# A change to a kernel

A Trainium2 kernel in raw Bass. Each change is traced through the code before it is run; then its result is given, and at the end why.

## The inputs

From the reference program:

~~~python
D_MODEL = 2048
BATCH = 1
SEQ = 256
DEPTH = 2
CHUNK = 64
Q_BLOCK = 128
FOX_HEAD_DIM = 128
FOX_HEADS = D_MODEL // (2 * FOX_HEAD_DIM)
FOX_WIDTH = FOX_HEADS * FOX_HEAD_DIM
CONV_CHANNELS = D_MODEL - FOX_WIDTH
CONV_WIDTH = 31
IN0_WIDTH = 3 * FOX_WIDTH + FOX_HEADS + 2 * CONV_CHANNELS
GDN_HEAD_DIM = 128
GDN_QK_HEADS = D_MODEL // GDN_HEAD_DIM
GDN_V_HEADS = 2 * GDN_QK_HEADS
GDN_QK_WIDTH = GDN_QK_HEADS * GDN_HEAD_DIM
GDN_V_WIDTH = GDN_V_HEADS * GDN_HEAD_DIM
GDN_QKV_WIDTH = 2 * GDN_QK_WIDTH + GDN_V_WIDTH
SHORT_CONV = 4
IN1_WIDTH = GDN_QKV_WIDTH + GDN_V_WIDTH + 2 * GDN_V_HEADS
D_FF = -(-8 * D_MODEL // (3 * 256)) * 256
N_EVEN = (DEPTH + 1) // 2
N_ODD = DEPTH // 2
NORM_EPS = 1e-6
kernel_name = "hybrid_fox_conformer_gdn_trunk"
~~~

The reference program's inputs, by name, type and shape:

~~~text
x: float32 [1, 256, 2048]
norm_mix0: float32 [1, 2048]
w_in0: float32 [1, 2048, 5128]
fgate_bias0: float32 [1, 8]
conv_w0: float32 [1, 31, 1024]
conv_b0: float32 [1, 1024]
conv_ln_g0: float32 [1, 1024]
conv_ln_b0: float32 [1, 1024]
w_out0: float32 [1, 2048, 2048]
norm_mix1: float32 [1, 2048]
w_in1: float32 [1, 2048, 12352]
short_conv1: float32 [1, 4, 8192]
a_log1: float32 [1, 32]
dt_bias1: float32 [1, 32]
o_norm1: float32 [1, 128]
w_out1: float32 [1, 4096, 2048]
norm_ffn: float32 [2, 2048]
w_gate: float32 [2, 2048, 5632]
w_up: float32 [2, 2048, 5632]
w_down: float32 [2, 5632, 2048]
final_norm: float32 [2048]
~~~

## The kernel

This version passes the check below. Parts that the changes do not touch are left out, as marked.

~~~python
import math
from contextlib import ExitStack
import concourse.bass as bass
from concourse import mybir
F32 = mybir.dt.float32
F32R = mybir.dt.float32r
BF16 = mybir.dt.bfloat16
ALU = mybir.AluOpType
ACT = mybir.ActivationFunctionType
AX = mybir.AxisListType
P = 128
T = 256
TT = T // P
D = 2048
KT = D // P
GW = 512
GM = GW // P
NCH = 4
# ... lines 19 to 22 left out
CT = 8
# ... lines 24 to 27 left out
SETS = 4
SQ = QK_HEADS // SETS
SV = V_HEADS // SETS
# ... lines 31 to 36 left out
class Group:
    def __init__(self, w, col, rhs, kind, kc=4, row=0, step=0, at=0, norm=None):
        self.w, self.col, self.rhs, self.kind = w, col, rhs, kind
        self.kc, self.row, self.step, self.at, self.norm = kc, row, step, at, norm
class Segment:
# ... lines 42 to 48 stand in the diff
    def __init__(self, s, i, b):
        self.s, self.i, self.b, self.g = s, i, b, s.groups[b]
        self.G = s.first + len(s.groups) * i + b
# ... lines 52 to 59 stand in the diff
    @property
    def silu(self):
        return self.count(self.s.silu, self.s.silu_of)
    @property
    def starts(self):
        return isinstance(self.i, int) and self.i == 0 and self.b == 0
def plan():
    def ffn(layer, norm):
# ... lines 68 to 72 left out
        def down(p, final=None):
            kc = 4 if p < 2 else 3
# ... lines 75 to 90 left out
    segs += [Segment("in1_first", 1, qkv(0)),
             Segment("in1", SETS - 1, z(0) + qkv(1), deltanet=True),
             Segment("in1_last", 1, z(SETS - 1) + [Group("out1", GW * n, "x", "resid", at=n) for n in range(4)],
# ... lines 94 to 104 stand in the diff
        s.resid, s.pair = resid, pair
        resid += s.n * sum(g.kind == "resid" for g in s.groups)
        if s.groups[0].kind == "gate":
            pair += s.n
    return segs
def trunk(nc, x, norm_mix0, w_in0, fgate_bias0, conv_w0, conv_b0, conv_ln_g0, conv_ln_b0, w_out0,
# ... lines 111 to 122 left out
    ctx = ExitStack()
    with ctx:
# ... lines 125 to 129 left out
        def sb(name, shape, dt=F32, at=None):
            size = 2 if dt == BF16 else 4
            for s in shape[1:]:
                size *= s
            if at is None:
                at = region((size + 31) // 32 * 32)
            return nc.alloc_sbuf_tensor_at(name, shape, dt, offset=base + at)
        base = (nc.sbuf_base + 31) // 32 * 32
        raw = sb("raw", [P, NCH, 4, GW])
        w_hi = sb("w_hi", [P, 2, 4, GW], F32R)
        w_lo = sb("w_lo", [P, 2, 4, GW], F32R)
# ... lines 141 to 143 left out
        hs = [sb(f"hs{p}", [P, KT, 2, T], F32R, at=h_at + p * 32768) for p in range(2)]
        r_at = region(KT * T * 4)
        xT = sb("xT", [P, KT, T], at=r_at)
        xn_at = region(8192)
# ... lines 148 to 154 stand in the diff
        rstd = sb("rstd", [P, T])
        ident = sb("ident", [P, P])
        ones = sb("ones", [P, P])
# ... lines 158 to 186 left out
        conv = sb("conv", [P, CT, T], at=xn_at)
# ... lines 188 to 211 left out
        gate_el = sb("gate_el", [P, 2 * TT, V_HEADS], at=slot_at[15] + 768)
        g_set = sb("g_set", [P, TT, SV])
        o_ss = sb("o_ss", [P, 2, 4])
# ... lines 215 to 231 stand in the diff
        wsm_in, wsm_hi, wsm_lo, wsm_mm = [sem(f"wsm_in{n}") for n in range(2)], sem("wsm_hi"), sem("wsm_lo"), sem("wsm_mm")
        sp_dve, sp_act = sem("sp_dve"), sem("sp_act")
        fox_pe0, fox_cp = sem("fox_pe0"), sem("fox_cp")
        glu_sig, glu_made, conv_step = sem("glu_sig"), sem("glu_made"), sem("conv_step")
        conv_start, conv_act, conv_pool = sem("conv_start"), sem("conv_act"), sem("conv_pool")
        ln_pe, ln_dve, ln_act = sem("ln_pe"), sem("ln_dve"), sem("ln_act")
        vt_pe, vt_act = sem("vt_pe"), sem("vt_act")
        fx_pe = [sem(f"fx_pe{p}") for p in range(2)]
        fx_dve = [sem(f"fx_dve{p}") for p in range(2)]
        fx_act = [sem(f"fx_act{p}") for p in range(2)]
        fx_pool = [sem(f"fx_pool{p}") for p in range(2)]
        gg_pe, gg_dve, gg_act = sem("gg_pe"), sem("gg_dve"), sem("gg_act")
        sc_step, conv_silu = sem("sc_step"), sem("conv_silu")
        l2_act, l2_pe, l2_dve, gset_ready = sem("l2_act"), sem("l2_pe"), sem("l2_dve"), sem("gset_ready")
        gd_pe = [sem(f"gd_pe{p}") for p in range(2)]
        gd_dve = [sem(f"gd_dve{p}") for p in range(2)]
        gd_act = [sem(f"gd_act{p}") for p in range(2)]
# ... lines 249 to 255 stand in the diff
            return {"x": xs, "h0": hs[0], "h1": hs[1]}[g.rhs]
        def walk(eng, visit, peel_first=True):
            before = None
            for s in segs:
                last = len(s.groups) - 1
                def round_(i, before, end):
                    for b in range(last + 1):
                        kc = s.next_kc if end and b == last else s.groups[(b + 1) % (last + 1)].kc
# ... lines 264 to 269 stand in the diff
                    round_(0, before, s.n == 1)
                if hi - lo == 1:
                    round_(lo, Place(s, lo - 1, last), lo == s.n - 1)
                elif hi > lo:
                    with eng.Fori(lo, hi) as i:
                        round_(i, Place(s, i - 1, last) if peel_first else None, False)
                if hi < s.n and s.n > lo:
                    round_(s.n - 1, Place(s, s.n - 2, last), True)
                before = Place(s, s.n - 1, last)
            return before
        def apart(pool):
            pool.sem_inc(pool_mark, 1)
        def set_of(here):
            return here.i if here.s.name == "in1" else SETS - 1
        def resid_no(here):
            return here.s.resid + (here.g.at if here.s.name == "in1_last" else here.i)
        def og_rows(j):
            return og_save[bass.ds(SV * P * j, SV * P), :].rearrange("(h p) t -> p h t", p=P)
        def rest(j, n):
            for _ in range(0 if isinstance(j, int) and j == SETS - 1 else n):
                yield
        def tick(steps, n=1):
            for _ in range(n):
                next(steps[0], None)
        def is_first(G):
            return isinstance(G, int) and G == 0
        def sync_program(sp_e):
            sp_e.dma_start(stage[:], x.rearrange("o (t p) d -> p (o t) d", p=P)).then_inc(x_in, 16)
            def load(here, before, kc):
                g, G = here.g, here.G
                w = weights[g.w]
                for c in range(NCH):
                    if not is_first(G):
                        sp_e.wait_ge(lo_ready, 8 * G + 2 * c - 6)
# ... lines 304 to 313 left out
        def pool_program(pool):
            steps = [0]
            def link(ins):
                steps[0] += 1
                ins.then_inc(const_step, 1)
                pool.wait_ge(const_step, steps[0])
# ... lines 320 to 355 left out
            for k in range(KT):
                pool.wait_ge(x_copied, k + 1)
                if k:
                    pool.wait_ge(sq_added, k)
                nc.gpsimd.tensor_tensor(sq_one[:], xT[:, k], xT[:, k], ALU.mult).then_inc(sq_made, 1)
                pool.wait_ge(sq_made, k + 1)
                nc.gpsimd.tensor_tensor(sq_acc[:], sq_acc[:], sq_one[:], ALU.add).then_inc(sq_added, 1)
            def resid_row(here, m):
                t0 = 4 * (here.g.at if here.s.name == "in1_last" else here.i)
                return xT[:, bass.ds(t0 + m, 1), :].rearrange("p a t -> p (a t)")
# ... lines 366 to 381 stand in the diff
                            nc.gpsimd.tensor_tensor(sq_one[:], row, row, ALU.mult).then_inc(sq_made, 1)
                            pool.wait_ge(sq_made, n + 1)
                            nc.gpsimd.tensor_tensor(sq_acc[:], sq_acc[:], sq_one[:], ALU.add).then_inc(sq_added, 1)
                if g.kind == "glu_gate":
                    pool.wait_ge(glu_sig, i + 1)
                    nc.gpsimd.tensor_tensor(u_pad[:, 4 * i:4 * i + 4, CONV_W - 1:], gt[:], ut[:],
                                            ALU.mult).then_inc(glu_made, 1)
# ... lines 389 to 395 stand in the diff
                    hb = hs[g.at % 2]
                    hi = hb[:, bass.ds(4 * i, 4), 0, :]
                    nc.gpsimd.tensor_copy(hi, ut[:]).then_inc(h_hi, 1)
                    pool.wait_ge(h_hi, q + 1)
                    apart(pool)
                    nc.gpsimd.tensor_tensor(hb[:, bass.ds(4 * i, 4), 1, :], ut[:], hi.bitcast(F32),
                                            ALU.subtract).then_inc(h_ready, 1)
            steps = [iter(())]
            def visit(here, before, kc):
                s, i, b, g = here.s, here.i, here.b, here.g
                if s.name == "out0" and here.starts:
                    fox_pool(pool)
                    before = None
# ... lines 409 to 412 left out
                if here.starts and g.kind == "resid" and g.norm is not None:
                    pool.wait_ge(ss_ready, g.norm)
                    pool.memset(sq_acc[:], 0.0).then_inc(sq_zeroed, 1)
                    pool.wait_ge(sq_zeroed, g.norm)
                if s.name == "down2" and s.resid < 16 and here.starts:
                    pool.wait_ge(acc_ready, 4 * s.first)
                    pool.dma_start(wsm[:], w_in1[0, :, BA_COL:BA_COL + 64]
                                   .rearrange("(k p) n -> p k n", p=P)).then_inc(wsm_in[1], 16)
                if s.deltanet:
                    if b == 0:
                        steps[0] = gdn_pool(pool, set_of(here))
                    if s.name == "in1_last" and b == 2:
                        pool.wait_ge(l2_dve, 2 * SETS)
                        pool.dma_start(qk_in[:].rearrange("p a b t -> p (a b) t"), og_rows(0)).then_inc(og_back, 16)
                    for c in range(NCH):
                        tick(steps, 6)
                        if s.name == "in1_last" and b == 2 and c == 0:
                            pool.wait_ge(og_ready, 2)
                            pool.dma_start(qk_in[:].rearrange("p a b t -> p (a b) t"), og_rows(1)).then_inc(og_back, 16)
                    if b == len(s.groups) - 1:
                        for _ in steps[0]:
                            pass
                        if s.name == "in1_last":
                            pool.dma_start(og_old[:], og_rows(2)).then_inc(og_back, 16)
            walk(pool, visit)
        def scalar_program(act):
            def split_hi(G, c, kc, h):
                act.wait_ge(raw_in[c], 16 * G + 16)
                if not (isinstance(G, int) and G == 0 and c < 2):
                    if c == 1:
                        act.wait_ge(acc_ready, 4 * G)
                    else:
# ... lines 445 to 462 stand in the diff
                    act.wait_ge(xn_ready, n + 1)
                    act_apart(act)
                    nc.scalar.activation(xs[:, bass.ds(4 * i, 4), 0, :], xn[:, 0], ACT.Copy).then_inc(xsh_ready, 1)
            def og_upper(c0, count, src):
                for c in range(c0, c0 + count):
                    k = 4 * (c % 4)
                    dst = xs if c < 4 else hs[0]
                    a = 4 * (c % 2)
                    nc.scalar.activation(dst[:, k:k + 4, 0, :], src[:, a:a + 4], ACT.Copy).then_inc(og_hi, 1)
            rows = [(norm_mix0, G_MIX0, 16), (norm_mix1, G_MIX1, 16), (norm_ffn, G_FFN0, 32),
# ... lines 473 to 489 left out
            nc.scalar.activation(vec[:], aux[0][:, 0:NVEC], ACT.Copy).then_inc(const_cp, 1)
            nc.scalar.activation(conv_w[:].rearrange("p w c -> p (w c)"), aux[1][:, 0:248], ACT.Copy).then_inc(const_cp, 1)
            nc.scalar.activation(short_w[:].rearrange("p w c -> p (w c)"), aux[2][:, 0:256], ACT.Copy).then_inc(const_cp, 1)
            nc.scalar.activation(bias[:], aux[3][:, 0:72], ACT.Copy).then_inc(const_cp, 1)
# ... lines 494 to 500 stand in the diff
                act.wait_ge(xn_ready, c + 1)
                nc.scalar.activation(xs[:, 4 * c:4 * c + 4, 0, :], xn[:, c % 2], ACT.Copy).then_inc(xsh_ready, 1)
            split_hi(0, 0, 4, 0)
            split_hi(0, 0, 4, 1)
            steps = [iter(())]
            def visit(here, before, kc):
                s, i, b, g, G = here.s, here.i, here.b, here.g, here.G
                if s.name == "out0" and here.starts:
                    post(before)
                    before = None
# ... lines 511 to 515 left out
                if s.name == "in1_last" and b == 2:
                    act.wait_ge(og_back, 16)
                    act.wait_ge(acc_ready, 4 * G)
                    og_upper(0, 2, qk_old)
                if s.name == "out1b" and here.starts:
                    for p in range(2):
                        act.wait_ge(gd_dve[p], ND * 2 * SETS)
                        act.wait_ge(gd_pe[p], NP * 2 * SETS)
                    act.wait_ge(og_back, 48)
                    og_upper(4, 2, og_old)
                    og_upper(6, 2, og)
                for c in range(NCH):
                    def split(h):
                        if c < NCH - 1:
                            split_hi(G, c + 1, g.kc, h)
                        elif kc:
                            split_hi(G + 1, 0, kc, h)
# ... lines 533 to 536 left out
                    if s.name == "in1_last" and b == 2 and c == 1:
                        act.wait_ge(og_back, 32)
# ... lines 539 to 541 left out
                    if here.starts and c == 1 and g.norm is not None and g.kind != "resid" and s.name in NORMED:
                        norm_act(act, g.norm)
                    narrow_act(act, here, c)
                    if s.name == "qkv":
                        conv_taps_act(act, 12 * i + 4 * b + c - 1)
# ... lines 547 to 553 stand in the diff
                    for _ in steps[0]:
                        pass
            walk(act, visit)
            norm_act(act, 4)
            for k in range(KT // 2):
                act.wait_ge(y_pe, k + 1)
# ... lines 560 to 575 stand in the diff
            kind = here.g.kind
# ... lines 577 to 583 stand in the diff
                for p in range(2):
                    act.wait_ge(gd_pe[p], NP * (2 * here.i + 1) + P_KT)
            dst = {"gdn_q": qk_in[:, 0], "gdn_k": qk_in[:, 1], "gdn_v0": vs[:, 0:4], "gdn_v1": vs[:, 4:8],
                   "gdn_z0": zs[:, 0:4], "gdn_z1": zs[:, 4:8]}[kind]
            src = gt if here.b in here.s.conv_of else ut
            nc.scalar.activation(dst, src[:], ACT.Silu).then_inc(conv_silu, 1)
        def norm_act(act, n):
            act.wait_ge(ss_ready, n + 1)
            nc.scalar.activation(rms[:], aux[0][:, 0:T], ACT.Sqrt, bias=eps[:, 0:1], scale=1.0 / D).then_inc(rms_ready, 1)
# ... lines 593 to 610 left out
        def small_act(act, which, n):
            act.wait_ge(wsm_in[which], 16)
            nc.scalar.activation(wsm_s[:, :, 0:n], wsm[:, :, 0:n], ACT.Copy).then_inc(wsm_hi, 1)
        def softplus_act(act, n):
            act.wait_ge(sp_dve, SPD * n + 3)
            nc.scalar.activation(sp[2][:], sp[1][:], ACT.Exp, scale=-1.0).then_inc(sp_act, 1)
            act.wait_ge(sp_dve, SPD * n + 4)
            nc.scalar.activation(sp[4][:], sp[3][:], ACT.Ln).then_inc(sp_act, 1)
        def fox_gate_act(act):
            act.wait_ge(fox_pe0, 1)
            nc.scalar.activation(ncT[:], aux[1][0:HEADS0, 0:T], ACT.Copy, scale=-math.sqrt(P)).then_inc(fox_cp, 1)
            nc.scalar.activation(cq[:].rearrange("p t h -> p (t h)"), aux[2][:, 0:16], ACT.Copy).then_inc(fox_cp, 1)
        def ln_act_steps(act):
            for h in range(HEADS0):
                if h == HEADS0 // 2:
                    act.wait_ge(ln_dve, 1)
                    nc.scalar.activation(u_sq[:], conv[:], ACT.Square).then_inc(ln_act, 1)
                act.wait_ge(vt_pe, h + 1)
                nc.scalar.activation(v_tok[:, h], aux[2 + h % 2][:, 0:T], ACT.Copy).then_inc(vt_act, 1)
            act.wait_ge(ln_pe, 2)
            nc.scalar.activation(rms[:], aux[1][:, 0:T], ACT.Sqrt, bias=eps[:, 0:1], scale=1.0 / 1024).then_inc(ln_act, 1)
# ... lines 632 to 668 left out
        def gdn_act(act, j):
# ... lines 670 to 675 left out
            for n in range(4):
                q = n < 2
                nc.scalar.activation(qk_sq[:, n // 2, 2 * (n % 2):2 * (n % 2) + 2, :].rearrange("p a t -> p (a t)"),
                                     aux[n][:], ACT.Ln, bias=eps[:, 1:2] if q else eps[:, 0:1],
                                     scale=float(P) if q else 1.0).then_inc(l2_act, 1)
# ... lines 681 to 690 left out
        def gdn_act_steps(act, j, u):
# ... lines 692 to 701 left out
            for p in range(2):
# ... lines 703 to 705 left out
                nc.scalar.activation(flat(slot[p][3][:]), aux[2 * p + 1][:], ACT.Copy).then_inc(gd_act[p], 1)
# ... lines 707 to 709 left out
            for lv in range(1, LEVELS):
                for p in range(2):
                    act.wait_ge(gd_pe[p], NP * n + P_LV(lv, 0))
                    nc.scalar.activation(flat(slot[p][2][:]), aux[2 * p][:], ACT.Copy).then_inc(gd_act[p], 1)
# ... lines 714 to 716 left out
                if lv < LEVELS - 1:
                    for p in range(2):
                        act.wait_ge(gd_pe[p], NP * n + P_LV(lv, 2))
                        nc.scalar.activation(flat(slot[p][6][:]), aux[2 * p][:], ACT.Copy).then_inc(gd_act[p], 1)
# ... lines 721 to 723 left out
            for p in range(2):
                act.wait_ge(gd_pe[p], NP * n + P_U)
                nc.scalar.activation(flat(slot[p][4][:]), aux[2 * p][:], ACT.Copy).then_inc(gd_act[p], 1)
                act.wait_ge(gd_pe[p], NP * n + P_W)
                nc.scalar.activation(flat(slot[p][5][:]), aux[2 * p + 1][:], ACT.Copy).then_inc(gd_act[p], 1)
# ... lines 729 to 731 left out
            for c in range(1, 4):
                t, r = c // 2, slice(64 * (c % 2), 64 * (c % 2) + 64)
                for p in range(2):
                    a = 2 * u + p
                    act.wait_ge(gd_dve[p], ND * n + D_VN(c))
                    for b in range(2):
                        nc.scalar.activation(slot[p][1][r, 2 * b + t, :], aux[2 * p][r, (2 + b) * P:(3 + b) * P], ACT.Copy,
                                             scale=gate_ec[r, t, bass.ds(SV * j + 2 * a + b, 1)]).then_inc(gd_act[p], 1)
# ... lines 740 to 754 left out
        def vector_program(dve):
            def split_lo(G, c, kc, h):
                dve.wait_ge(hi_ready, 8 * G + 2 * c + h + 1)
# ... lines 758 to 790 stand in the diff
                    return fox_tiles(here)
                return gt[:] if kind in ("gate", "glu_gate") else ut[:]
            def gain_split(n, i):
                for k in range(4):
                    kt = 4 * i + k
                    last = nc.vector.tensor_scalar(xn[:, 0, k],
                                                   xT[:, bass.ds(kt, 1), :].rearrange("p a t -> p (a t)"),
                                                   vec[:, bass.ds(NORM_COL[n] + kt, 1)], None, ALU.mult)
                last.then_inc(xn_ready, 1)
                dve.wait_ge(xsh_ready, 4 * n + i + 1)
                nc.vector.tensor_tensor(xs[:, bass.ds(4 * i, 4), 1, :], xn[:, 0],
# ... lines 802 to 817 stand in the diff
                    dst = xs if c < 4 else hs[0]
                    dve.wait_ge(og_hi, c + 1)
                    nc.vector.tensor_tensor(dst[:, k:k + 4, 1, :], src[:, a:a + 4], dst[:, k:k + 4, 0, :].bitcast(F32),
                                            ALU.subtract).then_inc(og_ready, 1)
            def conv_step_of(here, q):
                s = q // 2
                n0 = 4 * here.conv
                i, b = here.i, here.b - here.s.conv_of[0]
                j = i + 1 if here.s.name == "in1" else 0
                ct = (4 * j, 16 + 4 * j, 32 + 8 * j, 36 + 8 * j)[b]
# ... lines 828 to 834 stand in the diff
                        last = nc.vector.tensor_scalar(gt[:, m], ut[:, m], w, None, ALU.mult)
                    else:
                        last = nc.vector.scalar_tensor_tensor(gt[:, m, s:T], ut[:, m, 0:T - s], w, gt[:, m, s:T],
# ... lines 838 to 841 left out
            dve.wait_ge(x_copied, KT)
            for c in range(4):
                if c >= 2:
                    dve.wait_ge(xs_ready, c - 1)
# ... lines 846 to 853 left out
            split_lo(0, 0, 4, 0)
            split_lo(0, 0, 4, 1)
            steps = [iter(())]
# ... lines 857 to 863 stand in the diff
                if s.deltanet and b == 0:
                    steps[0] = gdn_dve(dve, set_of(here))
                qk_old = qk_in[:].rearrange("p a b t -> p (a b) t")
# ... lines 867 to 872 left out
                for c in range(NCH):
                    def split(h):
                        if c < NCH - 1:
                            split_lo(G, c + 1, g.kc, h)
# ... lines 877 to 882 stand in the diff
                    if c < NCH - 1 or not on:
                        split(1)
                    if s.name == "in1_last" and b == 2 and c == 1:
# ... lines 886 to 893 left out
                    if c < NCH - 1:
                        for h in range(4):
                            q = 4 * c + h - 2
                            tick(steps, 1 if on else 0)
# ... lines 898 to 920 stand in the diff
                nc.vector.tensor_tensor(sq_acc[:], sq_acc[:], one, ALU.add).then_inc(sq_added, 1)
            norm_dve(dve, 4)
            for c in range(4):
# ... lines 924 to 928 left out
        def first_lower(dve, c):
            dve.wait_ge(xsh_ready, c + 1)
            nc.vector.tensor_tensor(xs[:, 4 * c:4 * c + 4, 1, :], xn[:, c % 2],
                                    xs[:, 4 * c:4 * c + 4, 0, :].bitcast(F32), ALU.subtract).then_inc(xs_ready, 1)
        def norm_dve(dve, n):
            dve.wait_ge(rms_ready, 2 * n + 2)
            nc.vector.reciprocal(rstd[:], rms[:]).then_inc(rstd_ready, 1)
# ... lines 936 to 962 left out
        def fox_gate_dve(dve):
# ... lines 964 to 967 left out
            steps = [1]
# ... lines 969 to 1000 left out
        def gates_dve1(dve):
# ... lines 1002 to 1008 left out
            steps = [SPD + 1]
# ... lines 1010 to 1047 left out
        def conv_taps_act(act, n):
            if n == 0:
                act.wait_ge(glu_made, 2)
            for k in range(2 * n + 1, min(2 * n + 3, CONV_W)) if n >= 0 else ():
                if k > 2:
                    act.wait_ge(conv_pool, k - 2)
                for m in range(CT - CONV_DVE):
                    ct = CONV_DVE + m
                    last = nc.scalar.activation(prod[:, k % 2, m], u_pad[:, ct, k:k + T], ACT.Copy,
                                                scale=conv_w[:, k, ct:ct + 1])
# ... lines 1058 to 1138 left out
        def gdn_dve_steps(dve, j, u):
# ... lines 1140 to 1147 left out
            for p in range(2):
                dve.wait_ge(gd_pe[p], NP * n + P_KK)
                dve.wait_ge(gd_act[p], NA * n + A_DECAY)
                kk = aux[2 * p + 1][:, 0:256].rearrange("p (t i) -> p t i", t=TT)
# ... lines 1152 to 1326 left out
        def tensor_program(pe):
            mm, tr = nc.tensor.matmul, nc.tensor.transpose
            pe.wait_ge(const_in, 16 * 15)
            pe.wait_ge(const_step, N_CONST_PE)
            tr(aux[0][:, 0:NVEC], vrow[0:NVEC, 0, :], ident[0:NVEC, 0:NVEC]).then_inc(const_pe, 1)
            tr(aux[1][:, 0:124], vrow[0:124, 1, :], ident[0:124, 0:124]).then_inc(const_pe, 1)
            tr(aux[1][:, 124:248], vrow[0:124, 2, :], ident[0:124, 0:124]).then_inc(const_pe, 1)
            tr(aux[2][:, 0:128], vrow[:, 3, :], ident[:]).then_inc(const_pe, 1)
            tr(aux[2][:, 128:256], vrow[:, 4, :], ident[:]).then_inc(const_pe, 1)
            mm(aux[3][:, 0:72], ones[0:1, :], brow[:], start=True, stop=True).then_inc(const_pe, 1)
            pe.wait_ge(x_in, 16)
            for k in range(0, KT, 2):
                if k >= 8:
# ... lines 1340 to 1346 stand in the diff
                pe.wait_ge(sq_added, 16 * n + 16)
                mm(aux[0][:, 0:T], ones[:], sq_acc[:], start=True, stop=True)
                for t in range(TT):
                    last = mm(aux[0][:, T + t:T + t + 1], sq_acc[:, t * P:(t + 1) * P], ones[:, 0:1], start=True, stop=True)
                last.then_inc(ss_ready, 1)
            def narrow(which, n):
                pe.wait_ge(wsm_lo, which + 1)
                for t in range(TT):
                    o = aux[3][:, 2 * n * t:2 * n * (t + 1)]
                    for k in range(KT):
                        fr = slice(t * P, (t + 1) * P)
                        mm(o, xs[:, k, 0, fr], wsm_s[:, k, 0:2 * n], start=k == 0, stop=k == KT - 1,
                           skip_group_check=True)
                        last = mm(o[:, 0:n], xs[:, k, 1, fr], wsm_s[:, k, 0:n], start=False, stop=k == KT - 1,
                                  skip_group_check=True)
# ... lines 1362 to 1364 left out
            steps = [iter(())]
            def visit(here, before, kc_):
                s, i, b, g, G = here.s, here.i, here.b, here.g, here.G
                r = rhs_of(g)
                if s.name == "out0" and here.starts:
# ... lines 1370 to 1376 left out
                    for c in range(CT):
                        last = mm(aux[1][:, 0:T], ones[:], u_sq[:, c], start=c == 0, stop=c == CT - 1)
                    last.then_inc(ln_pe, 1)
                    fox_pe_steps(pe, mm, tr)
                if s.deltanet and b == 0:
                    steps[0] = gdn_pe(pe, mm, tr, set_of(here))
                for c in range(NCH):
                    pe.wait_ge(lo_ready, 8 * G + 2 * c + 2)
                    if s.name in NORMED and here.starts:
                        pe.wait_ge(xs_ready, 4 * g.norm + c + 1)
                    if s.name == "in1_last" and b == 2:
                        pe.wait_ge(og_ready, c + 1)
                    if s.name == "out1b":
                        pe.wait_ge(og_ready, 4 + c + 1)
                    if s.name.startswith("down"):
                        pe.wait_ge(h_ready, DOWN_NEEDS(s, g))
                    if s.name == "out0" and c == 0:
                        pe.wait_ge(ln_dve, 4)
                        for p in range(2):
                            pe.wait_ge(fx_dve[p], 5 * HEADS0 // 2)
                    for m in range(GM):
# ... lines 1398 to 1413 stand in the diff
                                elif m == GM - 1:
                                    last.then_inc(w_used, 1)
                            if s.deltanet and 4 * m + k in (2, 5, 7, 10, 12, 15):
                                tick(steps)
                    if s.name in NORMED and here.starts and c == 1:
                        norm(g.norm)
                n = G - s.first
                if s.name == "glu" and n == 0:
                    narrow(0, HEADS0)
                if s.name == "glu" and n == 1:
# ... lines 1424 to 1453 left out
            for k in range(KT // 2):
# ... lines 1455 to 1457 left out
                for t in range(TT):
                    for h in range(2):
                        last = tr(aux[(2 * k + t) % 4][:, h * P:(h + 1) * P], xT[:, 2 * k + h, t * P:(t + 1) * P], ident[:])
                last.then_inc(y_pe, 1)
        def DOWN_NEEDS(s, g):
# ... lines 1463 to 1469 stand in the diff
                    pe.wait_ge(vt_act, h - 1)
                for t in range(TT):
                    last = tr(aux[2 + h % 2][:, t * P:(t + 1) * P], vT[:, h, t * P:(t + 1) * P], ident[:])
# ... lines 1473 to 1672 left out
SPD = 12
# ... lines 1674 to 1733 left out
~~~

## The check

Each version is built for the chip and then run in the instruction-level simulator with its race detector on. The run must end, and the outputs must be finite and agree with the reference within bounds. A version can fail by a data race, a semaphore race, a deadlock, NaN or inf, wrong values, a read of memory that it has not written, or a refusal by the build. The simulator fills memory that was never written with NaN and refuses most reads of bytes that still belong to an earlier tile.

## Change 1, to the kernel above

~~~diff
--- before.py
+++ after.py
@@ -42,7 +42,6 @@
     def __init__(self, name, n, groups, deltanet=False):
         self.name, self.n, self.groups = name, n, groups
         self.deltanet = deltanet
-        self.scaled_of = [b for b, g in enumerate(groups) if g.kind != "resid"]
         self.conv_of = [b for b, g in enumerate(groups) if g.kind[:5] in ("gdn_q", "gdn_k", "gdn_v")]
         self.silu_of = [b for b, g in enumerate(groups) if g.kind.startswith("gdn")]
 class Place:
@@ -52,8 +51,10 @@
     def count(self, base, which):
         return base + len(which) * self.i + which.index(self.b)
     @property
-    def scaled(self):
-        return self.count(self.s.scaled, self.s.scaled_of)
+    def half(self):
+        n = len(self.s.groups)
+        assert isinstance(self.i, int) or n % 2 == 0
+        return (self.s.first + self.b + (n * self.i if n % 2 else 0)) % 2
     @property
     def conv(self):
         return self.count(self.s.conv, self.s.conv_of)
@@ -94,11 +95,10 @@
                      deltanet=True),
              Segment("out1b", 4, [Group("out1", 0, "h0", "resid", row=2048, step=GW, norm=3)])]
     segs += ffn(1, 3)
-    at = resid = pair = scaled = conv = silu = 0
+    at = resid = pair = conv = silu = 0
     for n, s in enumerate(segs):
-        s.first, s.scaled, s.conv, s.silu = at, scaled, conv, silu
+        s.first, s.conv, s.silu = at, conv, silu
         at += s.n * len(s.groups)
-        scaled += s.n * len(s.scaled_of)
         conv += s.n * len(s.conv_of)
         silu += s.n * len(s.silu_of)
         s.next_kc = segs[n + 1].groups[0].kc if n + 1 < len(segs) else 0
@@ -148,7 +148,6 @@
         xn = sb("xn", [P, 2, 4, T], at=xn_at)
         ut = sb("ut", [P, GM, T])
         gt = sb("gt", [P, GM, T])
-        tmp = sb("tmp", [P, 2, T])
         sq_acc = sb("sq_acc", [P, T])
         sq_one = sb("sq_one", [P, T])
         rms = sb("rms", [P, T])
@@ -215,17 +214,17 @@
         o_rs = sb("o_rs", [P, 2, 4])
         assert top[0] <= 212800, top[0]
         ctx.enter_context(nc.sbuf_tensor("arena", [P, top[0] // 4], F32))
-        acc = ctx.enter_context(nc.psum_tensor("acc", [P, GM, GW], F32))
+        acc = ctx.enter_context(nc.psum_tensor("acc", [P, 2, GM // 2, 2, T], F32))
         aux = [ctx.enter_context(nc.psum_tensor(f"aux{n}", [P, 512], F32)) for n in range(4)]
         def sem(name):
             return ctx.enter_context(nc.semaphore(name))
         raw_in = [sem(f"raw_in{n}") for n in range(NCH)]
         hi_ready, lo_ready, w_used = sem("hi_ready"), sem("lo_ready"), sem("w_used")
-        acc_ready, tmp_ready, acc_free = sem("acc_ready"), sem("tmp_ready"), sem("acc_free")
+        acc_ready, acc_free = sem("acc_ready"), sem("acc_free")
         const_in, x_in, const_step, const_pe, const_cp = (sem(n) for n in
             ("const_in", "x_in", "const_step", "const_pe", "const_cp"))
         x_trans, x_copied = sem("x_trans"), sem("x_copied")
-        resid_added, sq_made, sq_added = sem("resid_added"), sem("sq_made"), sem("sq_added")
+        sq_made, sq_added = sem("sq_made"), sem("sq_added")
         ss_ready, rms_ready, rstd_ready = sem("ss_ready"), sem("rms_ready"), sem("rstd_ready")
         xn_ready, xsh_ready, xs_ready = sem("xn_ready"), sem("xsh_ready"), sem("xs_ready")
         gate_silu, h_prod, h_hi, h_ready = sem("gate_silu"), sem("h_prod"), sem("h_hi"), sem("h_ready")
@@ -249,7 +248,7 @@
         gd_pool = [sem(f"gd_pool{p}") for p in range(2)]
         pool_mark, act_mark = sem("pool_mark"), sem("act_mark")
         fg_tmp, fox_lf = sem("fg_tmp"), sem("fox_lf")
-        og_saved, og_back, scaled = sem("og_saved"), sem("og_back"), sem("scaled")
+        og_saved, og_back = sem("og_saved"), sem("og_back")
         og_hi, og_ready, sq_zeroed = sem("og_hi"), sem("og_ready"), sem("sq_zeroed")
         y_made, y_pe, y_out, out_sent = sem("y_made"), sem("y_pe"), sem("y_out"), sem("out_sent")
         def rhs_of(g):
@@ -264,6 +263,11 @@
                         here = Place(s, i, b)
                         visit(here, before, kc)
                         before = here
+                if len(s.groups) % 2:
+                    for i in range(s.n):
+                        round_(i, before, i == s.n - 1)
+                        before = Place(s, i, last)
+                    continue
                 lo = int(peel_first or s.first == 0)
                 hi = s.n if s.next_kc == s.groups[0].kc else s.n - 1
                 if lo:
@@ -366,16 +370,10 @@
             def post(here):
                 s, i, g, G = here.s, here.i, here.g, here.G
                 if g.kind == "resid":
-                    R = resid_no(here)
-                    for m in range(GM):
-                        pool.wait_ge(acc_free, 4 * G + m + 1)
-                        apart(pool)
-                        row = resid_row(here, m)
-                        nc.gpsimd.tensor_tensor(row, row, ut[:, m], ALU.add).then_inc(resid_added, 1)
                     if g.norm is not None:
                         for m in range(GM):
                             n = 16 * g.norm + 4 * i + m
-                            pool.wait_ge(resid_added, 4 * R + m + 1)
+                            pool.wait_ge(acc_free, 2 * G + m // 2 + 1)
                             pool.wait_ge(sq_added, n)
                             apart(pool)
                             row = resid_row(here, m)
@@ -389,7 +387,7 @@
                 if g.kind == "up":
                     q = s.pair + i
                     pool.wait_ge(gate_silu, q + 1)
-                    pool.wait_ge(scaled, here.scaled + 1)
+                    pool.wait_ge(acc_free, 2 * G + 2)
                     nc.gpsimd.tensor_tensor(ut[:], gt[:], ut[:], ALU.mult).then_inc(h_prod, 1)
                     pool.wait_ge(h_prod, q + 1)
                     apart(pool)
@@ -445,18 +443,13 @@
                         act.wait_ge(w_used, 3 * G + (c - 1 if c else 0))
                 k = slice(0, 2) if h == 0 else slice(2, kc)
                 nc.scalar.activation(w_hi[:, c % 2, k], raw[:, c, k], ACT.Copy).then_inc(hi_ready, 1)
-            def sums(G, m):
-                act.wait_ge(acc_ready, 4 * G + m + 1)
-                if not (is_first(G) and m < 2):
-                    act.wait_ge(acc_free, 4 * G + m - 1)
-                nc.scalar.activation(tmp[:, m % 2], acc[:, m, T:2 * T], ACT.Copy).then_inc(tmp_ready, 1)
             def post(here):
                 s, i, g, G = here.s, here.i, here.g, here.G
                 if g.kind == "gate":
-                    act.wait_ge(scaled, here.scaled + 1)
+                    act.wait_ge(acc_free, 2 * G + 2)
                     nc.scalar.activation(gt[:], gt[:], ACT.Silu).then_inc(gate_silu, 1)
                 if g.kind == "glu_gate":
-                    act.wait_ge(scaled, here.scaled + 1)
+                    act.wait_ge(acc_free, 2 * G + 2)
                     nc.scalar.activation(gt[:], gt[:], ACT.Sigmoid).then_inc(glu_sig, 1)
                 if g.kind == "resid" and g.norm in (1, 2, 3):
                     n = 4 * g.norm + i
@@ -494,7 +487,7 @@
             for k in range(0, KT, 2):
                 act.wait_ge(x_trans, k // 2 + 1)
                 for h in range(2):
-                    nc.scalar.activation(xT[:, k + h], acc[:, (k // 2) % 4, h * T:(h + 1) * T], ACT.Copy)\
+                    nc.scalar.activation(xT[:, k + h], acc[:, (k // 4) % 2, (k // 2) % 2, h], ACT.Copy)\
                         .then_inc(x_copied, 1)
             act.wait_ge(const_step, N_CONST)
             for c in range(4):
@@ -547,7 +540,10 @@
                     if c < NCH - 1:
                         tick(steps, 4 if s.deltanet else 0)
                     else:
-                        in_turn(steps, s.deltanet, lambda m: sums(G, m), split)
+                        tick(steps, 2 if s.deltanet else 0)
+                        if s.deltanet:
+                            split(1)
+                        tick(steps, 4 if s.deltanet else 0)
                     if c == 2 and before is not None and before.g.kind.startswith("gdn"):
                         silu_act(act, before)
                 if s.deltanet and b == len(s.groups) - 1:
@@ -560,16 +556,6 @@
                 for t in range(TT):
                     nc.scalar.activation(stage[:, t, k * T:(k + 1) * T], aux[(2 * k + t) % 4][:, 0:T], ACT.Copy)\
                         .then_inc(y_out, 1)
-        def in_turn(steps, on, sum_, split):
-            for n, m in enumerate((0, None, 1, None, 2, 3)):
-                if on and n in (0, 1, 3, 4):
-                    tick(steps)
-                if m is not None:
-                    sum_(m)
-                if on and n in (2, 5):
-                    tick(steps)
-                if on and n == 1:
-                    split(1)
         def act_apart(act):
             act.sem_inc(act_mark, 1)
         def silu_act(act, here):
@@ -577,7 +563,7 @@
             if here.b in here.s.conv_of:
                 act.wait_ge(sc_step, 8 * here.conv + 8)
             else:
-                act.wait_ge(scaled, here.scaled + 1)
+                act.wait_ge(acc_free, 2 * here.G + 2)
             if here.s.name == "in1" and kind in ("gdn_q", "gdn_k"):
                 act.wait_ge(l2_dve, 2 * here.i + 2)
             if here.s.name == "in1" and kind == "gdn_v0":
@@ -758,33 +744,37 @@
                 k = slice(0, 2) if h == 0 else slice(2, kc)
                 nc.vector.tensor_tensor(w_lo[:, c % 2, k], raw[:, c, k], w_hi[:, c % 2, k].bitcast(F32),
                                         ALU.subtract).then_inc(lo_ready, 1)
-            def sums(here, m, dst):
-                dve.wait_ge(tmp_ready, 4 * here.G + m + 1)
-                nc.vector.tensor_tensor(dst, acc[:, m, 0:T], tmp[:, m % 2], ALU.add).then_inc(acc_free, 1)
+            def evict(here):
+                room(here)
+                scale = rstd[:].unsqueeze(1).to_broadcast([P, 2, T])
+                for q in range(GM // 2):
+                    dve.wait_ge(acc_ready, 4 * here.G + 2 * q + 2)
+                    if here.g.kind == "resid":
+                        t0 = 4 * (here.g.at if here.s.name == "in1_last" else here.i) + 2 * q
+                        rows = xT[:, bass.ds(t0, 2), :]
+                        nc.vector.tensor_tensor(rows, acc[:, here.half, q], rows, ALU.add).then_inc(acc_free, 1)
+                    else:
+                        nc.vector.tensor_tensor(place(here)[:, 2 * q:2 * q + 2], acc[:, here.half, q], scale, ALU.mult)\
+                            .then_inc(acc_free, 1)
             def fox_tiles(here):
                 return (qT, kT, vT)[int(here.g.kind[3])][:, 4 * here.i:4 * here.i + 4]
-            def room(here, before):
+            def room(here):
                 s, i, b, kind = here.s, here.i, here.b, here.g.kind
-                if kind == "resid":
-                    if not (isinstance(here.i, int) and resid_no(here) == 0):
-                        dve.wait_ge(resid_added, 4 * resid_no(here))
-                    if s.pair:
-                        dve.wait_ge(h_ready, s.pair)
-                    if s.name == "in1_last":
-                        dve.wait_ge(conv_silu, s.silu + 2)
-                elif kind == "gate":
+                if kind == "gate":
+                    if s.pair == 11 and here.starts:
+                        dve.wait_ge(conv_silu, 6 * SETS)
                     if not (isinstance(i, int) and i + s.pair == 0):
                         dve.wait_ge(h_prod, s.pair + i)
                 elif kind == "up":
                     if not (isinstance(i, int) and i + s.pair == 0):
                         dve.wait_ge(h_ready, s.pair + i)
-                    dve.wait_ge(resid_added, 4 * s.resid)
                 elif kind == "glu_val" and i:
                     dve.wait_ge(glu_made, i)
                 elif kind.startswith("gdn"):
-                    dve.wait_ge(resid_added, 4 * s.resid)
-                    if before is not None and before.g.kind.startswith("gdn"):
-                        dve.wait_ge(conv_silu, before.silu + 1)
+                    if s.name == "in1_first" and b == 0:
+                        dve.wait_ge(h_ready, 11)
+                    else:
+                        dve.wait_ge(conv_silu, here.silu)
             def place(here):
                 kind = here.g.kind
                 if kind.startswith("fox"):
@@ -802,16 +792,10 @@
                                         xs[:, bass.ds(4 * i, 4), 0, :].bitcast(F32), ALU.subtract).then_inc(xs_ready, 1)
             def post(here):
                 g = here.g
-                if g.kind == "resid":
-                    if g.norm in (1, 2, 3):
-                        dve.wait_ge(resid_added, 4 * resid_no(here) + 4)
-                        dve.wait_ge(xs_ready, 4 * g.norm + here.i)
-                        gain_split(g.norm, here.i)
-                    return
-                dve.wait_ge(acc_free, 4 * here.G + 4)
-                dst = place(here)
-                nc.vector.tensor_tensor(dst, dst, rstd[:].unsqueeze(1).to_broadcast([P, 4, T]), ALU.mult)\
-                    .then_inc(scaled, 1)
+                if g.kind == "resid" and g.norm in (1, 2, 3):
+                    dve.wait_ge(acc_free, 2 * here.G + 2)
+                    dve.wait_ge(xs_ready, 4 * g.norm + here.i)
+                    gain_split(g.norm, here.i)
             def og_lower(c0, count, src):
                 for c in range(c0, c0 + count):
                     k, a = 4 * (c % 4), 4 * (c % 2)
@@ -828,7 +812,7 @@
                 if s:
                     dve.wait_ge(sc_step, 2 * n0 + q - 1)
                 else:
-                    dve.wait_ge(scaled, here.scaled + 1)
+                    dve.wait_ge(acc_free, 2 * here.G + 2)
                 for m in range(2 * (q % 2), 2 * (q % 2) + 2):
                     w = short_w[:, 3 - s, bass.ds(ct + m, 1)]
                     if s == 0:
@@ -857,7 +841,7 @@
             def visit(here, before, kc):
                 s, i, b, g, G = here.s, here.i, here.b, here.g, here.G
                 if s.name == "out0" and here.starts:
-                    post(before)
+                    evict(before)
                     before = None
                     ln_dve_steps(dve)
                     fox_dve(dve)
@@ -877,6 +861,8 @@
                         elif kc:
                             split_lo(G + 1, 0, kc, h)
                     on = s.deltanet
+                    if c == 0 and before is not None:
+                        evict(before)
                     tick(steps, 1 if on and c < NCH - 1 else 0)
                     split(0)
                     tick(steps, 1 if on and c < NCH - 1 else 0)
@@ -898,23 +884,20 @@
                             if taps and 0 <= q < 8:
                                 conv_step_of(before, q)
                     else:
-                        room(here, before)
-                        dst = place(here)
-                        in_turn(steps, on, lambda m: sums(here, m, dst[:, m]), split)
+                        tick(steps, 2 if on else 0)
+                        if on:
+                            split(1)
+                        tick(steps, 4 if on else 0)
                 if s.deltanet and b == len(s.groups) - 1:
                     for _ in steps[0]:
                         pass
             here = walk(dve, visit)
-            R, i = resid_no(here), here.i
-            dve.wait_ge(sq_added, 16 * 4 + 4 * i)
-            for m in range(GM):
-                row = xT[:, 4 * i + m]
-                dve.wait_ge(acc_free, 4 * here.G + m + 1)
-                nc.vector.tensor_tensor(row, row, ut[:, m], ALU.add).then_inc(resid_added, 1)
+            evict(here)
+            i = here.i
             for m in range(GM):
                 row, n = xT[:, 4 * i + m], 16 * 4 + 4 * i + m
-                one = tmp[:, m % 2]
-                dve.wait_ge(resid_added, 4 * R + m + 1)
+                one = ut[:, m]
+                dve.wait_ge(acc_free, 2 * here.G + m // 2 + 1)
                 nc.vector.tensor_tensor(one, row, row, ALU.mult).then_inc(sq_made, 1)
                 dve.wait_ge(sq_made, n + 1)
                 dve.wait_ge(sq_added, n)
@@ -1340,7 +1323,7 @@
                     pe.wait_ge(x_copied, k - 6)
                 for h in range(2):
                     for t in range(TT):
-                        last = tr(acc[:, (k // 2) % 4, h * T + t * P:h * T + (t + 1) * P],
+                        last = tr(acc[:, (k // 4) % 2, (k // 2) % 2, h, t * P:(t + 1) * P],
                                   stage[:, t, (k + h) * P:(k + h + 1) * P], ident[:])
                 last.then_inc(x_trans, 1)
             def norm(n):
@@ -1398,16 +1381,17 @@
                         if c == 0:
                             if is_first(G):
                                 pe.wait_ge(x_copied, KT)
-                            else:
-                                pe.wait_ge(acc_free, 4 * G + m - 3)
+                            elif not (isinstance(G, int) and G == 1) and m % 2 == 0:
+                                pe.wait_ge(acc_free, 2 * G + m // 2 - 3)
                         for k in range(g.kc):
                             kk = g.kc * c + k
                             end = kk == NCH * g.kc - 1
                             cols = slice(m * P, (m + 1) * P)
-                            mm(acc[:, m, :], w_hi[:, c % 2, k, cols], r[:, kk], start=kk == 0, stop=end,
-                               skip_group_check=True)
-                            last = mm(acc[:, m, T:2 * T], w_lo[:, c % 2, k, cols], r[:, kk, 0], start=False,
-                                      stop=end, skip_group_check=True)
+                            o = acc[:, here.half, m // 2, m % 2]
+                            mm(o, w_hi[:, c % 2, k, cols], r[:, kk, 0], start=kk == 0, stop=False, skip_group_check=True)
+                            mm(o, w_hi[:, c % 2, k, cols], r[:, kk, 1], start=False, stop=False, skip_group_check=True)
+                            last = mm(o, w_lo[:, c % 2, k, cols], r[:, kk, 0], start=False, stop=end,
+                                      skip_group_check=True)
                             if k == g.kc - 1:
                                 if c == NCH - 1:
                                     last.then_inc(acc_ready, 1)
@@ -1463,7 +1447,7 @@
             layer_pairs = 0 if s.resid < 16 else 11
             return layer_pairs + min(11, 4 * (g.at + 1))
         def fox_values_pe(pe, tr, s):
-            pe.wait_ge(scaled, s.scaled)
+            pe.wait_ge(acc_free, 2 * s.first)
             pe.wait_ge(fox_cp, 2)
             for h in range(HEADS0):
                 if h >= 2:
~~~

### Trace

1. The hunks in order.
   - `scaled_of` and `scaled` go; `Place.half` is added, the parity of a group.
   - `plan` drops the `scaled` counter.
   - SBUF `tmp` goes.
   - PSUM `acc` changes from `[P, GM, GW]` to `[P, 2, GM // 2, 2, T]`; `tmp_ready`, `resid_added` and `scaled` go.
   - `walk` unrolls segments with an odd number of groups.
   - Pool: the residual add goes, and waits move to `acc_free`.
   - ACT: `sums` goes, waits move, the x-transpose copies get new `acc` indices, `in_turn` becomes ticks.
   - DVE: `sums` plus scaling becomes `evict(before)` at c == 0 of the next visit; `room` gets new waits; the tail uses `ut` as scratch.
   - PE: transposes get new indices, the `acc_free` wait becomes 2 per group, and three 256-column matmuls replace the 512-column one and the 256-column one.

2. Group parity. `half` returns `(first + b + n*i) % 2` for odd n, and drops `n*i` for even n. G is `first + n*i + b`, so both forms equal G % 2. Odd-n segments now get a Python int i from the new `walk` branch, so the assert holds. A `Place(s, i - 1, last)` made inside a `Fori` belongs to an even-n segment.

3. The `walk` branch. For a one-group segment with n = 4: i = 0..2 call `round_(i, before, False)`, where kc is the segment's own, and i = 3 passes True and takes `next_kc`. `before` is advanced each trip. Places match those of the old walk.

4. Slot reuse in PSUM: can PE overwrite a bank before DVE has read it? DVE gives two increments per group. The reader of group G-2, pair q, brings `acc_free` to 2(G-2)+q+1 = 2G+q-3. PE waits for `2 * G + m // 2 - 3` at m = 0 and m = 2. For G = 2 that is 1 and 2; for G = 10 it is 17 and 18. G = 1 uses the other half, two banks not yet used by a group; G = 0 waits `x_copied` 16, which covers the transposes. The values agree.

5. Does DVE read a bank that PE is still writing? `evict` waits for `acc_ready` of 4G + 2q + 2. Increments come at m = 0, 1, 2, 3 in c = 3, so for q = 0 both m = 0 and m = 1 are finished. PE then continues in another bank. No collision here.

6. Does deferring `evict` to the next visit form a cycle? In the visit of G, DVE waits for G-1's matmuls. Those need `lo_ready` of G-1, c = 3, which DVE issued by its c = 2 trip. ACT's matching upper parts are likewise issued a chunk ahead. For gdn groups `room` waits for `conv_silu` of `here.silu`; with `here` = G-1 that asks for the activation of G-2, which ACT issues at c == 2 of visit G-1, after the conv steps DVE issued in that same visit (q reaches 9, above 7). No cycle appears.

7. `gate` with s.pair == 11 waits for `6 * SETS` = 24 activations; the plan has 4 + 3·6 + 2 = 24. That value can be reached. `in1_first`, b = 0, waits `h_ready` 11, the pair count of layer 0, also reachable.

8. Residual rows. DVE now writes xT from `acc` plus xT and increments `acc_free`. Pool's square of row m waits `2 * G + m // 2 + 1`, the increment of the pair holding m. `gain_split` waits 2G+2. The operands are one PSUM input and one SBUF input, so the Trainium skill's page "PSUM — Partial Sum Buffer" limit of one PSUM tensor input for VectorE is kept.

9. The tail scratch `ut[:, m]`: the last user is Pool, building h from `ut`. PE waits `h_ready` before the down matmuls, and DVE's last `evict` follows `acc_ready` of those. The chain orders the overwrite.

10. The accumulation itself. The new tensor has, per partition, 2·2·2·256·4 = 8192 bytes, four banks of 2048. `acc[:, half, q]` is 2·256·4 = 2048 bytes, exactly one bank. So m = 0 takes columns 0..255 and m = 1 columns 256..511 of the same bank, on all 128 partitions. Before, each m had a bank alone: `mm(acc[:, m, :], ...)` opened all 512 columns and the lower product joined columns T..2T.

11. Are the two groups in a bank open at once? The loops are `for c in range(NCH)`, then `for m in range(GM)`, then `for k in range(g.kc)`, with `kk = g.kc * c + k` and `start=kk == 0`. For kc = 4, half 0, bank q = 0:
   - c = 0, m = 0, k = 0: `start` true, bits of the bank cleared, columns 0..255 written and set. The other matmuls up to kk = 3 accumulate.
   - c = 0, m = 1, k = 0: kk = 0 again, `start` true on columns 256..511.
   - c = 1, m = 0, kk = 4: `start=False` onto columns 0..255.

12. What does the second `start` do to m = 0? The Trainium skill's PSUM page says that a matmul with `first_mm` clears the written bits over the whole 2 KiB bank on the quadrants it writes, whichever columns it addresses, and that the data stays. It warns that a first group's next matmul then overwrites its partial sum, with no error raised. So at c = 1, kk = 4, the first w_hi matmul for m = 0 finds its bits clear and overwrites. The products of kk = 0..3 are lost. The matmuls after it find the bits set and add.

13. Could anything close this? Disjoint columns would be enough if `start` were set once per bank, on the first matmul issued there; here it is set for m = 0 and for m = 1. `skip_group_check=True` asks for the group check to be skipped. For m = 1 nothing resets the bits later (c = 1, m = 0 has `start=False`), so m = 1 keeps all 16 k tiles. m = 2 and m = 3 repeat the pattern in bank q = 1. A last group with kc = 3 loses kk = 0..2 of 12 in its even rows.

14. Size of the error. Each even m tile of every large projection, in both layers, misses a quarter of its contraction. The first group already carries this, and the values feed attention, convolution and feed-forward. They are finite, since overwritten data is a real product, so no NaN is implied.

15. The x transposes share a bank too: four `tr` calls into `acc[:, (k // 4) % 2, (k // 2) % 2, h, ...]`. Each writes its columns once and nothing accumulates, so cleared bits cost nothing. The reuse wait `x_copied >= k - 6` at k = 8 asks for the two copies of k = 0, and the bank index repeats after 8. In `norm` and `narrow` each group in a bank ends before the next opens.

16. Weighing. Semaphore counts, parity, residual order and scratch reuse all agree on the printed lines. The bits cleared by the second `start` are certain on every schedule, since PE order alone produces them. The run should reach its end with finite outputs far from the reference.

Verdict before the run: it gives wrong values (chance of passing: 4 in 100).

### Result

The version failed with a semaphore race.

~~~text
SemaphoreRace: DVE (I-11071) increments semaphore 116:sq_made from 76 to 77 and is not ordered after Pool (I-2532)'s wait for it >= 65, which can be met by Pool (I-2530) (incremented it to 65) and also by this update: on hardware the wait may pass after either.
~~~

## Trying a fix

The message: DVE raises `sq_made` from 76 to 77, unordered after Pool's wait for 65. Pool makes squares 65 to 76 for final norm rows i = 0..2; DVE makes the last four. DVE's first `sq_made` increment now follows only `evict` and an `acc_free` wait, while `dve.wait_ge(sq_added, n)` comes after it. The change deleted the earlier `dve.wait_ge(sq_added, 16 * 4 + 4 * i)`, a wait for 76. A repair must order Pool's add for square 76, hence all Pool's waits, before DVE's first square; one restored wait suffices. Separately, trace step 12 holds: the second `start` in a shared bank clears the first tile's bits. Only even m may start; odd m then overwrites through bits already clear.

~~~diff
--- before.py
+++ after.py
@@ -895,4 +895,5 @@
             evict(here)
             i = here.i
+            dve.wait_ge(sq_added, 16 * 4 + 4 * i)
             for m in range(GM):
                 row, n = xT[:, 4 * i + m], 16 * 4 + 4 * i + m
@@ -1389,5 +1390,6 @@
                             cols = slice(m * P, (m + 1) * P)
                             o = acc[:, here.half, m // 2, m % 2]
-                            mm(o, w_hi[:, c % 2, k, cols], r[:, kk, 0], start=kk == 0, stop=False, skip_group_check=True)
+                            mm(o, w_hi[:, c % 2, k, cols], r[:, kk, 0], start=kk == 0 and m % 2 == 0, stop=False,
+                               skip_group_check=True)
                             mm(o, w_hi[:, c % 2, k, cols], r[:, kk, 1], start=False, stop=False, skip_group_check=True)
                             last = mm(o, w_lo[:, c % 2, k, cols], r[:, kk, 0], start=False, stop=end,
~~~

Pool reaches `sq_added` 76 only after its last `sq_made` wait, so the restored wait orders the 77th increment, and Pool never waits on DVE's squares, so no cycle arises. In each bank the even tile starts first and clears all 512 columns; the odd tile overwrites and then adds. The `acc_free` wait at even m covers the whole bank. Remaining risk is another unordered access in the many moved waits that the first message hid. Chance of passing: 80 in 100.

The patched version passed the check.

The pass confirms that the two hunks together suffice; the patched version was not run on a chip. The restored wait cures the race by real order, and what it gives up is overlap of DVE's first tail square with Pool's last adds. The `start` hunk rests on the PSUM rule: no run tested either hunk alone, and none showed the wrong values. The shared banks and the deferred `evict` stay. The sentence that a repair must order Pool's add for square 76 before DVE's first square asks too much: it is enough for DVE's increment to be ordered after Pool's increment of `sq_made` to 76, because the increments that Pool's waits counted then all come first.

## Why change 1 failed

The message reports an increment that is not ordered after a wait it could satisfy. Such an increment races when it is also not ordered after the increments that the wait counted. DVE's first tail square was neither: its `evict` and its `acc_free` wait follow PE and DVE, not Pool's squares. Before the change, DVE waited for all of Pool's adds before it touched the semaphore.

The second rule is the PSUM page's: a `start` clears the written bits of its whole bank on the quadrants written, so groups open together there may have one `start`, on the first matmul issued.

On a chip Pool's wait could pass before its own `sq_one` product completes. Whether the sum would then read stale data is unclear: the GPSIMD page warns of different cores, while both instructions use the same partitions.

The trace in hindsight. Step 9 visited the tail but checked only the scratch `ut[:, m]`. Step 1 never listed the removed wait on `sq_added`, and step 16 declared "Semaphore counts, parity, residual order and scratch reuse all agree" without checking who else increments `sq_made`. The printed diff shows all that was needed: the wait deleted, and DVE's increment placed before its own `sq_added` wait.

Steps 10 to 12 hold by the PSUM page. The fault they describe stands as a second one, which the race hid and no run took to a value; the patched version lacks it. Step 16 put it first, and its expectation that the run would reach its end was false.

To carry over. When a change deletes a block, list each wait in it and ask which later increments it ordered, above all where two engines increment one semaphore and some engine waits on it.
